# A change to a kernel

A Trainium2 kernel in raw Bass. Each change is traced through the code before it is run; then its result is given, and at the end why.

## The inputs

From the reference program:

~~~python
D_MODEL = 1024
BATCH = 1
SEQ = 256
DEPTH = 2
DEC_BATCH = 8
DEC_SEQ = 4
PAST_LEN = 1024
PAGE_SIZE = 128
HEAD_DIM = 64
N_HEADS = D_MODEL // HEAD_DIM
H_SB = N_HEADS // 2
H_MOBA = N_HEADS - H_SB
MOBA_BLOCK = 256
MOBA_TOPK = 3
NSA_HQ = N_HEADS
NSA_HKV = 4
NSA_GROUP = NSA_HQ // NSA_HKV
CMP_BLOCK = 32
CMP_STRIDE = 16
CMP_HIDDEN = 256
SLC_BLOCK = 64
SLC_TOPK = 16
WINDOW = 512
D_FF = ((8 * D_MODEL + 3 * 256 - 1) // (3 * 256)) * 256
ROPE_THETA = 10000.0
NORM_EPS = 1e-6
SB_QBLOCK = 128
GATHER_QBLOCK = 16
N_EVEN = (DEPTH + 1) // 2
N_ODD = DEPTH // 2
EVEN_IN = 3 * N_HEADS * HEAD_DIM
ODD_IN = NSA_HQ * HEAD_DIM + 6 * NSA_HKV * HEAD_DIM + 3 * NSA_HQ
NEG_BIG = -1e30
FORCE_SCORE = 1e9
kernel_name = 'hybrid_stickbreak_moba_nsa_step'
_drawn_inputs = setup_inputs
def setup_inputs(seed: int = 0) -> dict:
    key = jax.random.key(seed)
    ks = jax.random.split(key, 24)
    n_pages = PAST_LEN // PAGE_SIZE
    n_pool = (5 * DEC_BATCH * n_pages + 3) // 4
    win_eff = min(WINDOW, PAST_LEN)
    f32 = jnp.float32
    def nrm(k, shape, scale=1.0):
        return jax.random.normal(k, shape, f32) * scale
    def gain(k, shape):
        return 1.0 + 0.02 * jax.random.normal(k, shape, f32)
    page_table = jax.random.permutation(ks[0], n_pool)[:DEC_BATCH * n_pages].reshape(DEC_BATCH, n_pages).astype(jnp.int32)
    return {
        'x_prompt': nrm(ks[1], (BATCH, SEQ, D_MODEL)),
        'x_sample': nrm(ks[2], (DEC_BATCH, DEC_SEQ, D_MODEL)),
        'cache_kv0': nrm(ks[3], (N_EVEN, n_pool, PAGE_SIZE, 2, N_HEADS, HEAD_DIM)),
        'cache_kv1': nrm(ks[4], (N_ODD, n_pool, PAGE_SIZE, 4, NSA_HKV, HEAD_DIM)),
        'state_win': nrm(ks[5], (N_ODD, DEC_BATCH, win_eff, 2, NSA_HKV, HEAD_DIM)),
        'page_table': page_table,
        'g_mix0': gain(ks[6], (N_EVEN, D_MODEL)),
        'w_in0': nrm(ks[7], (N_EVEN, D_MODEL, EVEN_IN), D_MODEL ** -0.5),
        'g_q0': gain(ks[8], (N_EVEN, HEAD_DIM)),
        'g_k0': gain(ks[9], (N_EVEN, HEAD_DIM)),
        'w_out0': nrm(ks[10], (N_EVEN, N_HEADS * HEAD_DIM, D_MODEL), (N_HEADS * HEAD_DIM) ** -0.5),
        'g_mix1': gain(ks[11], (N_ODD, D_MODEL)),
        'w_in1': nrm(ks[12], (N_ODD, D_MODEL, ODD_IN), D_MODEL ** -0.5),
        'g_q1': gain(ks[13], (N_ODD, HEAD_DIM)),
        'g_k1': gain(ks[14], (N_ODD, 3, HEAD_DIM)),
        'cmp_pe': nrm(ks[15], (N_ODD, 2, CMP_BLOCK, HEAD_DIM), 0.1),
        'cmp_w1': nrm(ks[16], (N_ODD, 2, CMP_BLOCK * HEAD_DIM, CMP_HIDDEN), (CMP_BLOCK * HEAD_DIM) ** -0.5),
        'cmp_w2': nrm(ks[17], (N_ODD, 2, CMP_HIDDEN, HEAD_DIM), CMP_HIDDEN ** -0.5),
        'w_out1': nrm(ks[18], (N_ODD, NSA_HQ * HEAD_DIM, D_MODEL), (NSA_HQ * HEAD_DIM) ** -0.5),
        'g_ffn': gain(ks[19], (DEPTH, D_MODEL)),
        'w_gu': nrm(ks[20], (DEPTH, D_MODEL, 2 * D_FF), D_MODEL ** -0.5),
        'w_down': nrm(ks[21], (DEPTH, D_FF, D_MODEL), D_FF ** -0.5),
    }
def setup_inputs(seed=0):
    import zlib
    import numpy as np
    out = dict(_drawn_inputs(seed))
    spreads = {}
    factors = {'g_mix0': 2.722,
     'g_q0': 8.0,
     'g_k0': 5.224,
     'g_mix1': 2.819,
     'g_q1': 8.0,
     'g_k1': 4.141,
     'g_ffn': 2.985,
     'cmp_pe': 4.449}
    for name, (base, spread) in spreads.items():
        noise = np.random.default_rng([zlib.crc32(name.encode()), seed]).standard_normal(out[name].shape)
        drawn = base * np.exp(spread * noise) if base else spread * noise
        out[name] = __import__('jax').numpy.asarray(drawn.astype(out[name].dtype))
    for name, factor in factors.items():
        out[name] = (out[name] * factor).astype(out[name].dtype)
    return out
~~~

## The kernel

This version passes the check below. Parts that the changes do not touch are left out, as marked.

~~~python
from contextlib import ExitStack
import concourse.bass as bass
from concourse import mybir
import numpy as np
F32 = mybir.dt.float32
I32 = mybir.dt.int32
ALU = mybir.AluOpType
ACT = mybir.ActivationFunctionType
AX = mybir.AxisListType.X
P = 128
D = 1024
KD = D // P
TP, NB, NQ = 256, 8, 4
TS = NB * NQ
T = TP + TS
PAST, PAGE = 1024, 128
NPG = PAST // PAGE
HD, NH, NKV = 64, 16, 4
DFF = 2816
FT = DFF // P
# ... lines 21 to 30 left out
SC = HD ** -0.5
NEG = -1e30
WT = (P, P, TS)
SLOTS = 3
SLOTW = 4096
PCMP_BANKS = (0, 1, 6, 7)
GU_FIRST, GU_BODY = 2, SLOTS
SP_ITS = (FT // 2 - SLOTS) // SLOTS
# ... lines 39 to 44 stand in the diff
    c["mean"] = np.full((P, P), 1.0 / D)
    r = np.arange(P)
    same = (r[:, None] // 16 == r[None, :] // 16) & (r[:, None] % 4 == r[None, :] % 4)
    c["group"] = same * 1.0
    q = r[:, None]
    k = np.arange(P)[None, :]
    diag = np.where(k <= q, 0.0, NEG)
# ... lines 52 to 65 left out
    for name, per in (("0", 32), ("1", 64)):
        ok, past = [], []
        for g in range(NB * per // P):
            b = g * (P // per) + q // per
            ok.append((tok // NQ == b) & (tok % NQ <= q % NQ))
            past.append((tok // NQ == b) & (tok % NQ < q % NQ))
# ... lines 72 to 79 left out
    at, off = 0, {}
    for name, a in c.items():
        off[name] = (at, a.shape[1])
        at += a.shape[1]
    return np.ascontiguousarray(np.concatenate(list(c.values()), 1).astype(np.float32)), off
def trunk(nc, off, x_prompt, x_sample, cache_kv0, cache_kv1, state_win, page_table, w_in0, w_out0, w_in1, w_out1,
# ... lines 86 to 88 left out
    with ctx:
        def sb(name, cols, dt=F32, rows=P):
            return ctx.enter_context(nc.sbuf_tensor(name, [rows, cols], dt))
        def sem(name):
            return ctx.enter_context(nc.semaphore(name))
        hT = sb("hT", KD * T)[:].rearrange("p (k t) -> p k t", t=T)
        xT = sb("xT", KD * T)[:].rearrange("p (k t) -> p k t", t=T)
        oT = xT
        ring = sb("ring", SLOTS * SLOTW)[:].rearrange("p (s n) -> p s n", s=SLOTS)
        proj_t = sb("proj", 3 * N0)
        proj = proj_t[:].rearrange("p (t n) -> p t n", t=3)
# ... lines 100 to 103 left out
        qT = sb("qT", KD * T)[:].rearrange("p (k t) -> p k t", t=T)
        kT = sb("kT", KD * T)[:].rearrange("p (k t) -> p k t", t=T)
        x2T, sqT = qT, kT
        big = sb("big", 2 * 8 * 512)
        KT = big[:].rearrange("p (b i n) -> p b i n", b=2, i=8)
        actT = big[:, 0:FT * T].rearrange("p (f t) -> p f t", t=T)
        KC = big[:].rearrange("p (b i o n) -> p b i o n", b=2, i=8, o=8)
        XTp = big[:, 0:8 * P].rearrange("p (i o n) -> p i o n", i=8, o=8)
        PTp = big[:, 2048:4096].rearrange("p (b n) -> p b n", b=2)
        R = sb("rows", 4 * RW)[:].rearrange("p (r n) -> p r n", r=4)
        pq = sb("pq", 2944)
        qb0 = pq[:, 0:2048].rearrange("p (b i c) -> p b i c", b=NB, i=8)
        PT0 = pq[:, 0:2304].rearrange("p (y c n) -> p y c n", y=2, c=9)
        qb1 = pq[:, 0:1024].rearrange("p (b i c) -> p b i c", b=NB, i=2)
# ... lines 118 to 123 stand in the diff
        kcp = sb("kcp", NKV * NCP)[:].rearrange("p (h n) -> p h n", h=NKV)
        vcp = sb("vcp", KVW)
        w2 = sb("w2", 4 * HD)[:].rearrange("p (k h n) -> p k h n", k=2, h=2)
        ct = sb("ct", sum(n for _, n in off.values()))
        gc = sb("gc", 4 * KD)
        gr = sb("gr", 6 * HD)
        pec = sb("pec", 32)
        cb = sb("cb", 4)
        rt = sb("rt", 3)
        rst = R[:, 3, 0:T]
        smp_t = sb("smp", 2 * P)
        smp = smp_t[:].rearrange("p (b n) -> p b n", b=2)
        pages = sb("pages", NB * NPG, I32, 1)
# ... lines 137 to 142 left out
        ps = [ctx.enter_context(nc.psum_tensor(f"ps{i}", [P, 512], F32)) for i in range(8)]
# ... lines 144 to 148 left out
        def rep(ap, axis, n):
            a = ap.unsqueeze(axis)
            shape = list(a.shape)
            shape[axis] = n
            return a.broadcast_to(shape)
        s_page, s_x, s_first, s_const, s_kv, s_out, s_w1 = (sem(n) for n in ("s_page", "s_x", "s_first", "s_const", "s_kv", "s_out", "s_w1"))
        s_slot = [sem(f"s_slot{i}") for i in range(SLOTS)]
        s_half = [sem(f"s_half{i}") for i in range(SLOTS)]
        x_t, x_e, y_t, y_e = sem("x_turned"), sem("x_kept"), sem("y_turned"), sem("y_kept")
        n_sq = [sem(f"squares{i}") for i in range(4)]
        n_ps = [sem(f"meansq{i}") for i in range(4)]
        n_rc = [sem(f"recip{i}") for i in range(4)]
        n_rs = [sem(f"rstd{i}") for i in range(4)]
        n_x = [sem(f"normed{i}") for i in range(4)]
        L2 = range(2)
        in_p, in_e, in_q = ([sem(f"{n}{i}") for i in L2] for n in ("in_done", "in_kept", "in_sample_kept"))
        q_rc, q_rs, q_d = [sem(f"qk_recip{i}") for i in L2], [sem(f"qk_rstd{i}") for i in L2], [sem(f"roped{i}") for i in L2]
        t_p, t_e = [sem(f"qk_turned{i}") for i in L2], [sem(f"qk_kept{i}") for i in L2]
        a_s, a_g, a_m = [sem(f"pscores{i}") for i in L2], sem("psigmoids"), [sem(f"pmax{i}") for i in L2]
        a_e, a_w, a_t = [sem(f"pexp{i}") for i in L2], [sem(f"pweights{i}") for i in L2], [sem(f"pturned{i}") for i in L2]
        a_te, a_pv, a_oe = [sem(f"pkept{i}") for i in L2], [sem(f"pvdone{i}") for i in L2], [sem(f"pokept{i}") for i in L2]
        qb_z, qb_d = [sem(f"qb_zero{i}") for i in L2], [sem(f"qb_ready{i}") for i in L2]
        k_p, k_a, k_d = ([sem(f"{n}{i}") for i in range(3)] for n in ("k_turned", "k_kept_act", "k_kept_dve"))
        k_s, k_n = [sem(f"dscores{i}") for i in L2], [sem(f"dnew{i}") for i in L2]
        r_sg, r_ps = sem("dsigmoids"), [sem(f"scores_read{i}") for i in L2]
        r_m, r_e = [sem(f"dmax{i}") for i in L2], [sem(f"dexp{i}") for i in L2]
        r_w, r_t, r_te = [sem(f"dweights{i}") for i in L2], [sem(f"dturned{i}") for i in L2], [sem(f"dkept{i}") for i in L2]
        v_c, v_x = [sem(f"pv_chunk{i}") for i in L2], [sem(f"heads_picked{i}") for i in L2]
        v_t, v_e = [sem(f"o_turned{i}") for i in L2], [sem(f"o_kept{i}") for i in L2]
        i_m, i_e, i_w, i_p = sem("cmp_max"), sem("cmp_exp"), sem("cmp_probs"), sem("importance")
        i_r = sem("importance_read")
        c_b, c_be, c_h, c_he, c_w, c_we = (sem(n) for n in ("cmp_bias", "cmp_bias_kept", "cmp_hidden", "cmp_silu", "cmp_out", "cmp_kept"))
        p_h, p_he, p_w, p_we = (sem(n) for n in ("pcmp_hidden", "pcmp_silu", "pcmp_out", "pcmp_kept"))
        g_s, g_d, g_l, g_p = sem("gates_done"), sem("gates_stored"), sem("gates_rows"), sem("gates_prompt")
        o_p, o_e = [sem(f"out_done{i}") for i in L2], [sem(f"out_added{i}") for i in L2]
# ... lines 184 to 189 stand in the diff
        ROPED = ([(1, 512, 8, 0), (3, 1536, 8, 1)],
                 [(0, 0, 8, 2), (1, 512, 8, 2), (2, NQ1, 4, 3), (3, NQ1 + 2 * KVW, 4, 4), (4, NQ1 + 4 * KVW, 4, 5)])
        def full_chunks(l, pos):
            return sum(nin[l][n] == 512 for n in IN_ORDER[l][:pos + 1])
        w_in = [w_in0[0].rearrange("(k p) n -> p k n", p=P), w_in1[0].rearrange("(k p) n -> p k n", p=P)]
        w_out = [w_out0[0].rearrange("(k p) n -> p k n", p=P), w_out1[0].rearrange("(k p) n -> p k n", p=P)]
        w1_h = cmp_w1[0].rearrange("k (i p) n -> p k i n", p=P)
        plan = []
        for i, n in enumerate(IN_ORDER[0]):
            plan.append((("in", 0, n), in_p[0], 3 * (i + 1)))
        plan.insert(1, (("late",), None, 0))
        for cc in range(16):
            plan.append((("k0", cc), k_p[0], 8 * (cc + 1)))
            if cc in (2, 3):
                plan.append((("w1r", cc - 2), None, 0))
        steps, nc_steps = [], 0
        for bp in range(NB // 2):
            if bp % 2 == 0:
                steps.append(("turn", bp // 2))
            for quarter in range(4):
                steps.append(("v", bp, quarter))
                if 4 * bp + quarter >= 2:
                    for _ in range(4):
                        steps.append(("c", nc_steps))
                        nc_steps += 1
            steps.append(("pick", bp))
            if bp >= 1:
                steps.append(("back", bp - 1))
        steps += [("c", n) for n in range(nc_steps, 8 * (NB + 1))]
        steps.append(("back", 3))
        for step in steps:
            if step[0] == "v":
                plan.append((("v0", step[1], step[2]), v_c[0], 4 * step[1] + step[2] + 1))
            elif step[0] == "c" and step[1] % 8 == 0 and step[1] // 8 < NB:
                plan.append((("cmp", step[1] // 8), k_p[1], step[1] + 8))
        def ffn_plan(l):
            for n in range(2):
                plan.append((("out", l, n), o_p[l], 4 * (n + 1)))
# ... lines 228 to 234 stand in the diff
        for k in range(2):
            plan.append((("w1", k), p_h, 2 * (k + 1)))
        order = [("k1", 0), ("k1", 1)]
        for g in range(4):
            order += [("k1", 2 * g + 2)] if g < 3 else []
            order += [("v1", 2 * g - 2), ("v1", 2 * g - 1)] if g >= 1 else []
            order += [("k1", 2 * g + 3)] if g < 3 else []
        order += [("v1", 6), ("v1", 7)]
        for kind, b in order:
            plan.append(((kind, b),) + ((k_p[2], 6 * (b + 1)) if kind == "k1" else (v_c[1], 2 * (b // 2) + 2)))
        ffn_plan(1)
        place, landed, fill = {}, {}, [0] * SLOTS
        landed_half, fill_half = {}, [0] * SLOTS
        ringed = [e for e in plan if e[2]]
        def n_dmas(name):
            return {"k0": 4, "v0": 4, "gu": 2, "cmp": NPG, "k1": NPG // 2 + 1, "v1": NPG // 2 + 1}.get(name[0], 1)
        for i, e in enumerate(ringed):
            s = i % SLOTS
            fill[s] += 16 * n_dmas(e[0])
            place[e[0]], landed[e[0]] = s, fill[s]
            if e[0][0] in ("k1", "v1"):
                fill_half[s] += 16 * (NPG // 2)
                landed_half[e[0]] = fill_half[s]
        def take(eng, *name):
            s = place[name]
            eng.wait_ge(s_slot[s], landed[name])
# ... lines 261 to 266 stand in the diff
        def page_jobs1(slot, kind, b):
            c = cache_kv1[0].rearrange("g s kv h d -> g s kv (h d)")
            return [(slot[:, r * KVW:(r + 1) * KVW], (c, b, r, 2 + (kind == "v1"))) for r in range(NPG)]
        def kept_k1(eng, b, i):
            if b % 2 == 0 and i % 2 == 1:
                eng.wait_ge(k_d[2], 3 * (b // 2) + i // 2 + 1)
            else:
                eng.wait_ge(k_a[2], 9 * (b // 2) + (3 + i + 1 if b % 2 else i // 2 + 1))
        block = ctx.enter_context(nc.Block())
        @block.sync
        def _(sp):
            n_first = off["group"][0]
            sp.dma_start(ct[:, 0:n_first], consts[:, 0:n_first]).then_inc(s_first, 16)
            for t in range(2):
                sp.dma_start(proj[:, t, 0:D], x_prompt[0, t * P:(t + 1) * P, :]).then_inc(s_x, 16)
            sp.dma_start(proj[0:TS, 2, 0:D], x_sample.rearrange("b q d -> (b q) d")).then_inc(s_x, 16)
            sp.dma_start(gc[:], gcol).then_inc(s_first, 16)
            sp.dma_start(pages[:], page_table.rearrange("b n -> (b n)").unsqueeze(0)).then_inc(s_page, 16)
            def late_constants():
                sp.dma_start(ct[:, n_first:], consts[:, n_first:]).then_inc(s_const, 16)
                sp.dma_start(gr[:], grow).then_inc(s_const, 16)
                sp.dma_start(pec[:], pecol).then_inc(s_const, 16)
                sp.dma_start(w2[:, :, :, :], cmp_w2[0].rearrange("k (h p) n -> p k h n", p=P)).then_inc(s_const, 16)
            sp.wait_ge(s_page, 16)
            i = 0
            for name, _, _ in plan:
                kind = name[0]
                if kind == "gu" and SLOTS <= name[2] < SLOTS + SP_ITS * SLOTS:
                    l, n = name[1:]
                    if n == SLOTS:
                        w = w_gu[l].rearrange("(k p) n -> p k n", p=P)
                        with sp.Fori(0, SP_ITS) as it:
                            for m in range(SLOTS):
                                s = (i + m) % SLOTS
                                sp.wait_ge(u_p[l], 2 * SLOTS * it + 2 * (m + 1))
                                d = ring[:, s, :].rearrange("p (k n) -> p k n", k=8)
                                for j in range(2):
                                    sp.dma_start(d[:, :, j * 256:(j + 1) * 256],
                                                 w[:, :, bass.ds(SLOTS * 256 * it + (j * DFF + (SLOTS + m) * 256), 256)]
# ... lines 306 to 311 left out
                if kind == "w1r":
                    if name[1] == 0:
                        sp.wait_ge(t_p[0], 12)
                        sp.wait_ge(s_kv, 48)
                        for t in range(3):
                            sp.dma_start(proj[:, t, 0:8 * CH].rearrange("p (i n) -> p i n", n=CH),
                                         w1_h[:, t // 2, 8 * (t % 2):8 * (t % 2) + 8, :]).then_inc(s_w1, 16)
                    else:
                        sp.wait_ge(a_pv[0], NH)
                        for t in range(2):
                            sp.dma_start(proj[:, t, 8 * CH:12 * CH].rearrange("p (i n) -> p i n", n=CH),
# ... lines 323 to 330 stand in the diff
                if kind == "in":
                    l, n = name[1:]
                    w = nin[l][n]
                    jobs = [(slot[:, 0:8 * w].rearrange("p (k n) -> p k n", k=8), w_in[l][:, :, n * 512:n * 512 + w])]
                elif kind == "out":
                    l, n = name[1:]
                    jobs = [(slot.rearrange("p (k n) -> p k n", k=8), w_out[l][:, :, n * 512:(n + 1) * 512])]
                elif kind == "gu":
# ... lines 339 to 343 left out
                elif kind == "down":
# ... lines 345 to 348 left out
                elif kind in ("k0", "v0"):
# ... lines 350 to 357 left out
                elif kind == "cmp":
                    c = cache_kv1[0].rearrange("g s (two kv) h d -> g s two (kv h d)", two=2)
                    jobs = [(slot[:, r * 512:(r + 1) * 512], (c, name[1], r, 0)) for r in range(NPG)]
                elif kind in ("k1", "v1"):
                    b, v = name[1], int(kind == "v1")
                    jobs = page_jobs1(slot, kind, b)[:NPG // 2]
                    jobs.append((slot[:, NPG * KVW:(NPG + NWB) * KVW].rearrange("p (r n) -> p r n", r=NWB),
# ... lines 365 to 368 left out
                for dst, src in jobs:
                    if isinstance(src, tuple):
                        c, b, pg, part = src
                        src = c[page(sp, b, pg), :, part, :].rearrange("g s n -> (g s) n")
                    sp.dma_start(dst, src).then_inc(s_slot[s], 16)
        @block.tensor
        def _(pe):
            mm = nc.tensor.matmul
# ... lines 377 to 386 left out
            def mean_rows(i):
                pe.wait_ge(n_sq[i], KD)
# ... lines 389 to 395 left out
            def mean_cols(i):
                pe.wait_ge(n_sq[i], KD)
# ... lines 398 to 400 left out
            def project_in(l):
                for i, n in enumerate(IN_ORDER[l]):
                    w = nin[l][n]
                    src = take(pe, "in", l, n)[:, 0:8 * w].rearrange("p (k n) -> p k n", k=8)
# ... lines 405 to 424 left out
            def turn_qk(l, lo, hi):
# ... lines 426 to 438 left out
                if hi < 11 or l == 0:
                    pe.wait_ge(t_e[l], hi)
            def prompt0():
                def scores(h):
# ... lines 443 to 449 left out
                    mm(ps[h % 2][:, P:3 * P], q[:, P:2 * P], k[:, 0:2 * P], start=True, stop=True).then_inc(a_s[0], 1)
# ... lines 451 to 457 left out
                def values(h):
# ... lines 459 to 464 left out
                    mm(o[:, P:2 * P], proj[:, 1, v:v + HD], PTp[:, h % 2, 256:384], start=False, stop=True).then_inc(a_pv[0], 1)
# ... lines 466 to 474 left out
            def decode_k0():
                pe.wait_ge(qb_d[0], 1)
                for cc in range(17):
                    if cc < 16:
                        src = take(pe, "k0", cc)
# ... lines 480 to 517 left out
            def turn_weights0(g):
                pe.wait_ge(r_w[0], 2 * (g + 1))
                for i in range(6):
# ... lines 521 to 524 left out
                    for c in range(c0, min(c0 + 4, 9)):
                        w = P if c < 8 else TS
                        last = turn(ps[7][0:w, (c - c0) * P:(c - c0 + 1) * P], R[:, 3 * y, c * P:c * P + w])
                    last.then_inc(r_t[0], 1)
                pe.wait_ge(r_te[0], 6 * (g + 1))
            def values0(bp, quarter):
                if quarter == 0 and bp >= 1:
                    pe.wait_ge(v_x[0], bp)
                src = take(pe, "v0", bp, quarter)
                for r in range(2):
                    c = quarter * 2 + r
                    for b2 in range(2):
                        q = 32 * (2 * (bp % 2) + b2)
                        for y in range(2):
                            lo = b2 * 64 + y * 32
                            a = (b2 * 2 + r) * D + y * 512
                            last = mm(ps[5][lo:lo + 32, :], PT0[:, y, c, q:q + 32], src[:, a:a + 512], start=c == 0, stop=False)
                if quarter == 3:
                    for b2 in range(2):
                        q = 32 * (2 * (bp % 2) + b2)
                        for y in range(2):
                            lo = b2 * 64 + y * 32
                            last = mm(ps[5][lo:lo + 32, :], PT0[0:TS, y, 8, q:q + 32],
                                      proj[0:TS, 2, 2 * D + y * 512:2 * D + (y + 1) * 512], start=False, stop=True)
                last.then_inc(v_c[0], 1)
            def project_out(l):
                for n in range(2):
                    src = take(pe, "out", l, n).rearrange("p (k n) -> p k n", k=8)
                    for j in range(4):
# ... lines 554 to 556 left out
                        for k in range(KD):
                            last = mm(ps[4 + j][:, 0:T], src[:, k, j * P:(j + 1) * P], oT[:, k, :], start=k == 0, stop=k == KD - 1)
                        last.then_inc(o_p[l], 1)
            def ffn(l):
                def gate_up(n, it=0):
                    slot = place[("gu", l, n)]
                    pe.wait_ge(s_slot[slot], 32 * it + landed[("gu", l, n)])
                    src = ring[:, slot, :].rearrange("p (k n) -> p k n", k=8)
                    for j in range(2):
                        f = 2 * n + j
                        if f >= 3:
                            pe.wait_ge(u_u[l], 2 * GU_BODY * it + f - 2)
                        for y in range(2):
                            for k in range(KD):
                                if f == 0 and y == 0:
                                    pe.wait_ge(n_x[2 * l + 1], k + 1)
                                last = mm(ps[2 * (f % 3) + y][:, 0:T], src[:, k, y * 256 + j * P:y * 256 + (j + 1) * P],
                                          x2T[:, k, :], start=k == 0, stop=k == KD - 1)
                        last.then_inc(u_p[l], 1)
                        if f == 0:
                            mean_cols(2 * l + 1)
                for n in range(GU_FIRST):
                    gate_up(n)
# ... lines 580 to 595 stand in the diff
                if b >= 1:
                    pe.wait_ge(c_we, 2 * b)
                for par in range(2):
                    for kp in range(2):
                        for hf in range(2):
                            h = 2 * kp + par
                            last = mm(ps[6][par * 64:par * 64 + 64, kp * NCS:(kp + 1) * NCS], w2[:, 0, hf, :],
                                      hid[:, hf, h * NCS:(h + 1) * NCS], start=hf == 0, stop=hf == 1)
                last.then_inc(c_w, 1)
            def second_v(b):
                pe.wait_ge(c_he, 4 * b + 4)
                pe.wait_ge(c_we, 2 * b + 1)
                for h in range(NKV):
                    for hf in range(2):
                        last = mm(ps[6][0:NCS, P + h * HD:P + (h + 1) * HD], hid[:, hf, h * NCS:(h + 1) * NCS], w2[:, 1, hf, :],
# ... lines 611 to 613 left out
            def compress(n):
                bb, i = n // 8, n % 8
                if n == 0:
# ... lines 617 to 619 left out
                    for j in range(4):
                        last = mm(ps[0][:, j:j + 1], pew[:, j * P:(j + 1) * P], C("mean", 0, 1), start=True, stop=True)
                    last.then_inc(c_b, 1)
                    pe.wait_ge(c_be, 1)
                if bb < NB:
                    if i == 0:
                        cmp_src[0] = take(pe, "cmp", bb)
# ... lines 627 to 634 left out
                if bb >= 1:
# ... lines 636 to 643 left out
                    for o in range(8 * (i % 2), 8 * (i % 2) + 8):
                        last = mm(ps[j % 2][:, 0:NKV * NCS], w1r(j // 2, o)[:, (j % 2) * P:(j % 2 + 1) * P],
# ... lines 646 to 655 left out
            def compress_prompt():
                for k in range(2):
# ... lines 658 to 660 left out
                    src = take(pe, "w1", k).rearrange("p (i n) -> p i n", i=16)
# ... lines 662 to 726 left out
            def compressed_and_new(g):
                if g >= 1:
                    pe.wait_ge(r_ps[1], g)
                for b2 in range(2):
                    b, lo = 2 * g + b2, 64 * b2
# ... lines 732 to 754 left out
            def importance(g):
# ... lines 756 to 758 left out
                mm(ps[4][:, 0:64], C("group"), R[:, 2, (g % 2) * 256:(g % 2) * 256 + 64], start=True, stop=True).then_inc(i_p, 1)
            def turn_weights1(g):
# ... lines 761 to 763 left out
                for i in range(4):
# ... lines 765 to 767 left out
                    if i < 3:
                        for c in range(4):
                            j = 4 * i + c
                            src = R[:, 0, j * P:(j + 1) * P] if j < 8 else R[:, 1, (j - 8) * P:(j - 7) * P]
                            last = turn(bank[:, c * P:(c + 1) * P], src)
                    else:
                        turn(bank[0:TS, 0:P], R[:, 0, PAST:PAST + TS])
                        turn(bank[0:TS, P:2 * P], R[:, 1, WIN:WIN + TS])
                        a = (g % 2) * 256 + 128
                        last = turn(bank[0:NCS, 2 * P:3 * P], R[:, 2, a:a + NCS])
                    last.then_inc(r_t[1], 1)
            def values1(g):
# ... lines 780 to 782 left out
                src = [take(pe, "v1", 2 * g + b2) for b2 in range(2)]
                o = [ps[5][64 * b2:64 * b2 + 64, 0:KVW] for b2 in range(2)]
                for j in range(12):
                    for b2 in range(2):
                        mm(o[b2], PT1[:, j, 64 * b2:64 * b2 + 64], src[b2][:, j * KVW:(j + 1) * KVW], start=j == 0, stop=False)
                for br in range(2):
                    v = NQ1 + (3 + 2 * br) * KVW
                    for b2 in range(2):
                        mm(o[b2], PT1[0:TS, 12 + br, 64 * b2:64 * b2 + 64], proj[0:TS, 2, v:v + KVW], start=False, stop=False)
                for b2 in range(2):
                    mm(o[b2], PT1[0:NCS, 14, 64 * b2:64 * b2 + 64], vc[0:NCS, 2 * g + b2, :],
# ... lines 794 to 801 left out
            for step in steps:
                if step[0] == "turn":
                    turn_weights0(step[1])
                elif step[0] == "v":
                    values0(*step[1:])
                elif step[0] == "back":
                    turn_o(0, step[1])
                elif step[0] == "c":
                    compress(step[1])
            pe.wait_ge(a_oe[0], 8)
            pe.wait_ge(v_e[0], 4)
# ... lines 813 to 819 stand in the diff
            turn_qk(1, 0, 6)
            pe.wait_ge(q_d[1], 9)
            turn_qk(1, 6, 8)
            compress_prompt()
            prompt1()
            pe.wait_ge(a_oe[1], 8)
            pe.wait_ge(qb_d[1], 1)
            compressed_and_new(0)
            for b in range(2):
                src = take(pe, "k1", b)
                for i in range(6):
                    turn_k1(src, b, i)
            importance(0)
            for g in range(4):
                if g < 3:
                    src = take(pe, "k1", 2 * g + 2)
                for i in range(6):
                    scores_k1(g, i)
                    if g < 3:
                        if g >= 1 and i == 0:
                            pe.wait_ge(r_te[1], 4 * g)
                        turn_k1(src, 2 * g + 2, i)
                if g >= 1:
                    values1(g - 1)
                if g < 3:
                    compressed_and_new(g + 1)
                    src = take(pe, "k1", 2 * g + 3)
                    for i in range(6):
                        turn_k1(src, 2 * g + 3, i)
# ... lines 849 to 858 left out
            pe.wait_ge(d_e[1], KD)
            for t in range(3):
                for j in range(2):
                    for i in range(4):
                        last = turn(ps[2 * t + j][0:WT[t], i * P:(i + 1) * P], hT[:, 4 * j + i, t * P:t * P + WT[t]])
                    last.then_inc(y_t, 1)
        @block.scalar
        def _(act):
# ... lines 867 to 869 left out
            for t in range(3):
                for j in range(2):
                    act.wait_ge(x_t, 2 * t + j + 1)
                    v = ps[2 * t + j][:, :].rearrange("p (i n) -> p i n", i=4)
                    copy(hT[:, 4 * j:4 * j + 4, t * P:t * P + WT[t]], v[:, :, 0:WT[t]]).then_inc(x_e, 1)
            def squares(i, ready):
                for k in range(KD):
                    act.wait_ge(ready, k + 1 if i else 6)
                    f(sqT[:, k, :], hT[:, k, :], ACT.Square).then_inc(n_sq[i], 1)
            def project_in(l):
# ... lines 880 to 890 left out
                for i, n in enumerate(IN_ORDER[l]):
                    w = nin[l][n]
                    b = (i % 2) * 3
                    for t in range(2):
                        act.wait_ge(in_p[l], 3 * i + t + 1)
                        f(proj[:, t, n * 512:n * 512 + w], ps[b + t][:, 0:w], ACT.Copy, scale=rt[:, t:t + 1]).then_inc(in_e[l], 1)
                    act.wait_ge(in_p[l], 3 * i + 3)
                    if w == 512:
# ... lines 899 to 901 left out
                        f(smp[:, full % 2, :], ps[b + 2][:, 0:P], ACT.Copy, scale=rt[:, 2:3]).then_inc(in_e[l], 1)
                    else:
                        f(proj[0:TS, 2, n * 512:n * 512 + w], ps[b + 2][0:TS, 0:w], ACT.Copy, scale=rt[0:TS, 2:3]).then_inc(in_e[l], 1)
# ... lines 905 to 941 left out
            def prompt0():
                def probs(h):
                    b = h % 2
                    act.wait_ge(a_s[0], h + 1)
                    if h < 8:
# ... lines 947 to 949 left out
                        f(R[:, 1, b * 384:b * 384 + 384], ps[b][:, 0:384], ACT.Sigmoid, scale=-SC).then_inc(a_g, 1)
                    else:
                        act.wait_ge(a_m[0], h - 7)
                        for t, (lo, hi) in enumerate(((0, 128), (128, 384))):
                            last = f(R[:, 1, b * 384 + lo:b * 384 + hi], R[:, 0, b * 384 + lo:b * 384 + hi], ACT.Exp,
                                     scale=SC, bias=st[:, 8 * b + 2 + t:8 * b + 3 + t], accum_out=st[:, 8 * b + 4 + t:8 * b + 5 + t])
# ... lines 956 to 1012 left out
            def ffn(l):
                act.wait_ge(n_rc[2 * l + 1], 1)
                f(rst, R[:, 3, T:2 * T], ACT.Sqrt).then_inc(n_rs[2 * l + 1], 1)
                def silu(j, it=0):
                    a = (j % 2) * T
                    act.wait_ge(u_g[l], 2 * it + j + 1)
                    if j >= 2:
                        act.wait_ge(u_e[l], 2 * it + j - 1)
                    f(R[:, 1, a:a + T], R[:, 0, a:a + T], ACT.Silu).then_inc(u_a[l], 1)
# ... lines 1022 to 1143 left out
            for t in range(3):
                for j in range(2):
                    act.wait_ge(y_t, 2 * t + j + 1)
                    if t == 0 and j == 0:
                        act.wait_ge(s_kv, 48 + 16 * 5 + 16 * NB)
                    copy(proj[0:WT[t], t, j * 512:(j + 1) * 512], ps[2 * t + j][0:WT[t], :]).then_inc(y_e, 1)
        @block.vector
        def _(dve):
            v = nc.vector
            chained = [0]
            def link(ins):
                chained[0] += 1
                ins.then_inc(ch, 1)
                dve.wait_ge(ch, chained[0])
            tt, ts = v.tensor_tensor, v.tensor_scalar
# ... lines 1159 to 1162 left out
            def norm_cols(i):
                dve.wait_ge(n_ps[i], 1)
                link(ts(R[:, 3, T:2 * T], ps[7][:, 0:T], EPS, None, ALU.add))
                v.reciprocal(R[:, 3, T:2 * T], R[:, 3, T:2 * T]).then_inc(n_rc[i], 1)
                dve.wait_ge(n_rs[i], 1)
            def norm_rope(l):
                A, B = R[:, 0, 0:512], R[:, 1, 0:512]
                h0 = 0
                for gi, (n, c, H, g) in enumerate(ROPED[l]):
# ... lines 1172 to 1187 left out
                    for t in range(3):
# ... lines 1189 to 1198 left out
                        tt(X, a, b, ALU.add).then_inc(q_d[l], 1)
                        dve.wait_ge(q_d[l], 3 * gi + t + 1)
                    h0 += H
            def prompt0():
# ... lines 1203 to 1209 left out
                def first(h):
# ... lines 1211 to 1218 left out
                def second(h):
                    b, S, K, W, E = views(h)
                    if h < 8:
# ... lines 1222 to 1234 left out
                        tt(W[:, 128:384], S[:, 128:384], E[:, 130:386], ALU.mult).then_inc(a_w[0], 1)
# ... lines 1236 to 1253 left out
            def drop_least(vals, n, neg):
                link(v.tensor_reduce(st[:, 42:43], vals, AX, ALU.min))
                link(v.scalar_tensor_tensor(st[:, 60:60 + n], vals, st[:, 42:43], C("rank", 0, n), ALU.is_le, ALU.mult))
                link(v.reduce_max(st[:, 43:44], st[:, 60:60 + n], AX))
                link(ts(neg, st[:, 60:60 + n], st[:, 43:44], NEG, ALU.is_ge, ALU.mult))
            def rows0(g):
                dve.wait_ge(k_s[0], 64 * (g + 1))
                dve.wait_ge(k_n[0], g + 1)
                S, E = R[:, 3, :], R[:, 2, :]
                for j in range(2):
                    last = v.reduce_sum(st[:, 48 + 2 * j:50 + 2 * j], ps[2 + j][:, :].rearrange("p (n k) -> p n k", n=2), AX)
                link(last)
# ... lines 1266 to 1268 left out
                for j in range(4):
                    ts(S[:, j * 256:(j + 1) * 256], ps[2 + j // 2][:, (j % 2) * 256:(j % 2 + 1) * 256], st[:, 76 + j:77 + j],
                       None, ALU.add)
                dve.wait_ge(r_sg, g + 1)
                tt(S[:, PAST:PAST + TS], ps[4][:, 32:64], C("newneg0", g * TS, (g + 1) * TS), ALU.add).then_inc(r_ps[0], 1)
                dve.wait_ge(r_ps[0], g + 1)
                link(v.reduce_max(st[:, 44:45], S[:, 0:PAST + TS], AX))
                ts(st[:, 40:41], st[:, 44:45], -SC, None, ALU.mult).then_inc(r_m[0], 1)
                G, K = R[:, 0, :], R[:, 1, :]
                n = PAST + TS
                v.memset(E[:, n:n + 1], 1.0)
                link(tt(K[:, PAST:n], K[:, PAST:n], C("newnot", g * TS, (g + 1) * TS), ALU.max))
                v.tensor_tensor_scan(E[:, 0:n][:, ::-1], K[:, 0:n][:, ::-1], zero.broadcast_to([P, n]), 1.0, ALU.mult, ALU.max)
                link(tt(G[:, PAST:n], G[:, PAST:n], C("newpast", g * TS, (g + 1) * TS), ALU.mult))
                tt(G[:, 0:n], G[:, 0:n], E[:, 1:n + 1], ALU.mult).then_inc(r_w[0], 1)
                dve.wait_ge(r_e[0], g + 1)
                link(v.reciprocal(st[:, 45:46], st[:, 41:42]))
                ts(S[:, 0:n], S[:, 0:n], st[:, 45:46], None, ALU.mult).then_inc(r_w[0], 1)
            def pick(l, i):
# ... lines 1288 to 1291 left out
                A = R[:, 2, 512:512 + H * HD]
                link(tt(A.rearrange("p (h d) -> p h d", h=H), ps[5][:, 0:H * HD].rearrange("p (h d) -> p h d", h=H),
                        rep(C(f"head{l}"), 2, HD), ALU.mult))
                v.reduce_sum(osm[:, i % 2, :], A.rearrange("p (h d) -> p d h", h=H), AX).then_inc(v_x[l], 1)
            def project_out(l):
                for i in range(KD):
                    dve.wait_ge(o_p[l], i + 1)
                    tt(hT[:, i, :], hT[:, i, :], ps[4 + i % 4][:, 0:T], ALU.add).then_inc(o_e[l], 1)
            def ffn(l):
                norm_cols(2 * l + 1)
                def scale(j, it=0):
                    a, more = (j % 2) * T, 2 * GU_BODY * it
                    dve.wait_ge(u_p[l], more + j + 1)
                    if j >= 2:
                        dve.wait_ge(u_a[l], more + j - 1)
                        dve.wait_ge(u_e[l], more + j - 1)
                    tt(R[:, 0, a:a + T], ps[2 * (j % 3)][:, 0:T], rst, ALU.mult).then_inc(u_g[l], 1)
# ... lines 1309 to 1321 stand in the diff
                    dve.wait_ge(c_b, 1)
                    ts(cb[:, :], ps[0][:, 0:4], float(D), None, ALU.mult).then_inc(c_be, 1)
                if bb < NB and i < 4:
                    dve.wait_ge(k_p[1], 8 * bb + 2 * i + 2)
                    if bb >= 2:
                        dve.wait_ge(c_h, 4 * (bb - 1))
                    x = ps[3][:, :].rearrange("p (n o r) -> p o n r", o=8, r=2)
# ... lines 1329 to 1336 left out
                last_step = n == 8 * (NB + 1) - 1
# ... lines 1338 to 1341 left out
            def prompt1():
# ... lines 1343 to 1346 left out
                for t in range(2):
                    gv = gates[:, t, :].rearrange("p (h r) -> p h r", r=3)
                    for j, br in enumerate(GATE_ORDER):
# ... lines 1350 to 1353 left out
                link(last)
                def views(h):
                    W, b = R[:, h % 3, :], 24 * (h % 3)
# ... lines 1357 to 1359 left out
                def first(h):
# ... lines 1361 to 1365 left out
                    tt(W[:, 0:384], A[:, 0:384], C("causal"), ALU.add)
                    tt(W[:, 384:768], B[:, 0:384], C("causal"), ALU.add)
                    link(tt(W[:, 768:798], A[:, 384:414], C("cmpcausal"), ALU.add))
                    for x, lo, hi, step in parts:
                        last = v.reduce_max(st[:, b + lo:b + hi:step], x, AX)
                    link(last)
                    ts(st[:, b + 6:b + 12], st[:, b:b + 6], -SC, None, ALU.mult).then_inc(a_m[1], 1)
                def second(h):
# ... lines 1374 to 1414 left out
            def rows1(g):
# ... lines 1416 to 1426 left out
                tt(W[:, WIN:WIN + TS], ps[3][:, 96:128], new, ALU.add).then_inc(r_ps[1], 1)
# ... lines 1428 to 1438 left out
            for k in range(KD):
                ts(xT[:, k, :], hT[:, k, :], gc[:, k:k + 1], None, ALU.mult).then_inc(n_x[0], 1)
# ... lines 1441 to 1475 left out
        def _(pool):
            flat_state = state_win[0].rearrange("b w two h d -> b w (two h d)")
            flat_win = win_sample[0].rearrange("b w two h d -> b w (two h d)")
            pool.memset(pq[:], 0.0).then_inc(qb_z[0], 1)
# ... lines 1480 to 1493 left out
            def gate_up(l):
                with pool.Fori(0, FT // 2) as it:
                    for j in range(2):
                        a = j * T
                        pool.wait_ge(u_a[l], 2 * it + j + 1)
                        pool.wait_ge(u_u[l], 2 * it + j + 1)
                        nc.gpsimd.tensor_tensor(big[:, bass.ds(2 * T * it + a, T)], R[:, 1, a:a + T], R[:, 2, a:a + T],
                                                ALU.mult).then_inc(u_e[l], 1)
# ... lines 1502 to 1506 left out
            for t in range(2):
                pool.dma_start(kv[t], proj[:, t, D:N0]).then_inc(s_kv, 16)
            pool.dma_start(kv0_sample[0].rearrange("b q two h d -> (b q) (two h d)"), proj[0:TS, 2, D:N0]).then_inc(s_kv, 16)
# ... lines 1510 to 1522 left out
            for i in range(16):
                for k in range(2):
# ... lines 1525 to 1532 left out
                    nc.gpsimd.tensor_tensor(acc, acc, smp_t[:, 0:CH], ALU.add).then_inc(c_a if (i, k) == (15, 1) else pch, 1)
# ... lines 1534 to 1537 left out
            nc.gpsimd.memset(pq[:, 0:1024], 0.0).then_inc(qb_z[1], 1)
# ... lines 1539 to 1542 left out
            for t in range(2):
                rows = slice(t * P, (t + 1) * P)
                pool.dma_start(kv1_prompt[0, 0, rows].rearrange("p k h d -> p (k h d)"), proj[:, t, NQ1:NQ1 + 4 * KVW]).then_inc(s_kv, 16)
                pool.dma_start(win_prompt[0, 0, rows].rearrange("p k h d -> p (k h d)"), proj[:, t, NQ1 + 4 * KVW:NQ1 + 6 * KVW]).then_inc(s_kv, 16)
            pool.dma_start(kv1_sample[0].rearrange("b q k h d -> (b q) (k h d)"), proj[0:TS, 2, NQ1:NQ1 + 4 * KVW]).then_inc(s_kv, 16)
            for b in range(NB):
                pool.dma_start(flat_win[b, WIN - NQ:WIN, :], proj[b * NQ:(b + 1) * NQ, 2, NQ1 + 4 * KVW:NQ1 + 6 * KVW]).then_inc(s_kv, 16)
# ... lines 1550 to 1553 left out
            pool.wait_ge(g_d, 16 * NB)
# ... lines 1555 to 1566 left out
            for i, (name, _, _) in enumerate(ringed):
                if name[0] not in ("k1", "v1"):
                    continue
                _, freed, value = ringed[i - SLOTS]
                pool.wait_ge(freed, value)
                for dst, (c, b, pg, part) in page_jobs1(ring[:, i % SLOTS, :], *name)[NPG // 2:]:
                    pool.dma_start(dst, c[page(pool, b, pg), :, part, :].rearrange("g s n -> (g s) n")).then_inc(s_half[i % SLOTS], 16)
# ... lines 1574 to 1581 left out
            pool.wait_ge(s_out, 16 * (NB + 3))
            pool.wait_ge(s_kv, 48 + 16 * 5 + 16 * NB)
# ... lines 1584 to 1587 left out
def kernel(**inputs):
# ... lines 1589 to 1600 left out
    args = [nc.dram_tensor("in_" + n, a.shape, mybir.dt.from_np(a.dtype), kind="ExternalInput").ap() for n, a in arrays.items()]
    args += [nc.dram_tensor(f"out_{i}", s, F32, kind="ExternalOutput").ap() for i, s in enumerate(_OUTS)]
    args.append(nc.dram_tensor("gate_scratch", (NB, NH, NQ, 3), F32, kind="Internal").ap())
# ... lines 1604 to 1606 left out
~~~

## The check

Each version is built for the chip and then run in the instruction-level simulator with its race detector on. The run must end, and the outputs must be finite and agree with the reference within bounds. A version can fail by a data race, a semaphore race, a deadlock, NaN or inf, wrong values, a read of memory that it has not written, or a refusal by the build. The simulator fills memory that was never written with NaN and refuses most reads of bytes that still belong to an earlier tile.

## Change 1, to the kernel above

~~~diff
--- before.py
+++ after.py
@@ -39,6 +39,9 @@
 GU_ITS = (FT // 2 - GU_FIRST) // GU_BODY
 RW = 1060
 GATE_ORDER = (1, 2, 0)
+DOWN_ORDER = ((1, 5, 2, 3, 7, 6, 4), (1, 2, 4, 5, 6, 7, 3), (1, 2, 4, 5, 6, 7, 3), (1, 2, 5, 6, 7, 3, 4))
+DOWN_SUMS = {5: 0, 6: 1, 7: 2, 3: 3}
+HK, HT = FT // 2, T // 2
 def constants():
     c = {}
     c["ident"] = np.eye(P)
@@ -118,6 +121,9 @@
         PT1 = pq[:, 1024:2944].rearrange("p (j n) -> p j n", j=15)
         pew = pq[:, 2304:2304 + 2 * CH]
         hid = pq[:, 2304:2304 + 2 * 252].rearrange("p (j n) -> p j n", j=2)
+        dsum = proj_t[:, 0:4 * HK * P].rearrange("p (i k n) -> p i k n", i=4, k=HK)
+        tsum = [big[:, FT * T:FT * T + HK * HT], proj_t[:, 5632:5632 + HK * HT], pq[:, 0:HK * HT], proj_t[:, 7216:7216 + HK * HT]]
+        tsum = [x.rearrange("p (k n) -> p k n", k=HK) for x in tsum]
         hidp = pq[:, 2304:2304 + 4 * 60].rearrange("p (j n) -> p j n", j=4)
         kc = sb("kc", NB * 2 * NCS)[:].rearrange("p (b i n) -> p b i n", b=NB, i=2)
         vc = sb("vc", NB * KVW)[:].rearrange("p (b n) -> p b n", b=NB)
@@ -184,6 +190,7 @@
         u_p, u_g, u_u, u_a, u_e = ([sem(f"{n}{i}") for i in L2] for n in ("gu_done", "g_scaled", "u_scaled", "silu_done", "act_kept"))
         c_a = sem("pe_times_w1")
         d_p, d_e = [sem(f"down_done{i}") for i in L2], [sem(f"down_added{i}") for i in L2]
+        d_w, d_x = [sem(f"down_weights_summed{i}") for i in L2], [sem(f"act_summed{i}") for i in L2]
         ch, pch = sem("vector_chain"), sem("pool_chain")
         nin = [[min(512, n - c) for c in range(0, n, 512)] for n in (N0, N1)]
         IN_ORDER = ([1, 3, 0, 2, 4, 5], [0, 1, 2, 3, 5, 4])
@@ -228,7 +235,9 @@
             for n in range(FT // 2):
                 plan.append((("gu", l, n), u_p[l], 2 * (n + 1)))
             for n in range(8):
-                plan.append((("down", l, n), d_p[l], n + 1))
+                last = (1, 2)[n % 2], (1, 4)[n % 2]
+                done = max(DOWN_ORDER[n // 2].index(x) for x in last) + 1
+                plan.append((("down", l, n), d_p[l], 7 * (n // 2) + done))
         ffn_plan(0)
         for i, n in enumerate(IN_ORDER[1]):
             plan.append((("in", 1, n), in_p[1], 3 * (i + 1)))
@@ -261,6 +270,14 @@
             if name in landed_half:
                 eng.wait_ge(s_half[s], landed_half[name])
             return ring[:, s, :]
+        def down_weights(eng, l, cg):
+            s = [take(eng, "down", l, 2 * cg + kh)[:, 0:HK * 256].rearrange("p (k n) -> p k n", k=HK) for kh in range(2)]
+            q = {(j, kh): s[kh][:, :, j * P:(j + 1) * P] for j in range(2) for kh in range(2)}
+            return {1: q[0, 0], 2: q[0, 1], 4: q[1, 1], 0: q[1, 0],
+                    5: dsum[:, 0], 6: dsum[:, 1], 7: dsum[:, 2], 3: dsum[:, 3]}
+        def down_out(cg):
+            b = ((2, 3, 6), (4, 5, 7))[cg % 2]
+            return {x: ps[b[n // 3]][:, (n % 3) * HT:(n % 3 + 1) * HT] for n, x in enumerate(DOWN_ORDER[cg])}
         def page(eng, b, pg):
             return bass.ds(eng.value_load(pages[0:1, b * NPG + pg:b * NPG + pg + 1], min_val=0,
                                           max_val=cache_kv0.shape[1] - 1), 1)
@@ -323,8 +340,10 @@
                                          w1_h[:, 1, 8 + 4 * t:12 + 4 * t, :]).then_inc(s_w1, 16)
                     continue
                 if i >= SLOTS:
-                    _, freed, value = ringed[i - SLOTS]
+                    before, freed, value = ringed[i - SLOTS]
                     sp.wait_ge(freed, value)
+                    if before[0] == "down":
+                        sp.wait_ge(d_w[before[1]], 4 * (before[2] // 2 + 1))
                 s = i % SLOTS
                 slot = ring[:, s, :]
                 i += 1
@@ -580,16 +599,29 @@
                 with pe.Fori(0, GU_ITS) as it:
                     for n in range(GU_FIRST, GU_FIRST + GU_BODY):
                         gate_up(n, it)
-                pe.wait_ge(u_e[l], FT)
-                for n in range(8):
-                    cg, kh = n // 2, n % 2
-                    src = take(pe, "down", l, n)[:, 0:11 * 256].rearrange("p (k n) -> p k n", k=11)
-                    if cg >= 2 and kh == 0:
-                        pe.wait_ge(d_e[l], 2 * (cg - 1))
-                    for j in range(2):
-                        for k in range(11):
-                            last = mm(ps[(cg % 2) * 2 + j][:, 0:T], src[:, k, j * P:(j + 1) * P], actT[:, kh * 11 + k, :],
-                                      start=kh == 0 and k == 0, stop=kh == 1 and k == 10)
+                for cg in range(4):
+                    down(l, cg)
+            def down(l, cg):
+                lhs, out = down_weights(pe, l, cg), down_out(cg)
+                act = [[actT[:, kh * HK:(kh + 1) * HK, t * HT:(t + 1) * HT] for t in range(2)] for kh in range(2)]
+                rhs = {1: act[0][0], 2: act[1][0], 3: act[1][1], 4: tsum[3], 5: tsum[0], 6: tsum[1], 7: tsum[2]}
+                need_t = {5: 1, 7: 6, 6: 6, 4: 7}
+                if cg == 0:
+                    pe.wait_ge(u_u[l], 20)
+                    pe.wait_ge(u_e[l], HK)
+                elif cg == 1:
+                    pe.wait_ge(u_u[l], FT)
+                else:
+                    pe.wait_ge(d_e[l], 2 * (cg - 1))
+                for x in DOWN_ORDER[cg]:
+                    if x in DOWN_SUMS:
+                        pe.wait_ge(d_w[l], 4 * cg + DOWN_SUMS[x] + 1)
+                    if x in need_t and cg == 0:
+                        pe.wait_ge(d_x[l], need_t[x])
+                    for k in range(HK):
+                        if cg == 0 and x == 2 and k in (0, HK - 1):
+                            pe.wait_ge(u_e[l], FT - 1 if k == 0 else FT)
+                        last = mm(out[x], lhs[x][:, k, :], rhs[x][:, k, :], start=k == 0, stop=k == HK - 1)
                     last.then_inc(d_p[l], 1)
             def second_k(b):
                 pe.wait_ge(c_he, 4 * b + 2)
@@ -813,7 +845,7 @@
             pe.wait_ge(c_we, 2 * NB)
             project_out(0)
             ffn(0)
-            pe.wait_ge(d_e[0], 5)
+            pe.wait_ge(d_e[0], 6)
             project_in(1)
             pe.wait_ge(in_e[1], 3 * len(nin[1]))
             pe.wait_ge(q_d[1], 6)
@@ -1309,13 +1341,69 @@
                     tt(R[:, 2, a:a + T], ps[2 * (j % 3) + 1][:, 0:T], rst, ALU.mult).then_inc(u_u[l], 1)
                 for j in range(2 * GU_FIRST):
                     scale(j)
-                with dve.Fori(0, GU_ITS) as it:
+                with dve.Fori(0, GU_ITS - 1) as it:
                     for j in range(2 * GU_FIRST, 2 * (GU_FIRST + GU_BODY)):
                         scale(j, it)
-                for i in range(KD):
-                    cg, j = i // 2, i % 2
-                    dve.wait_ge(d_p[l], 2 * (cg + 1))
-                    tt(hT[:, i, :], hT[:, i, :], ps[(cg % 2) * 2 + j][:, 0:T], ALU.add).then_inc(d_e[l], 1)
+                act = [[actT[:, kh * HK:(kh + 1) * HK, t * HT:(t + 1) * HT] for t in range(2)] for kh in range(2)]
+                def sum_act(lo, hi):
+                    a = [[x[:, lo:hi, :] for x in row] for row in act]
+                    t = [x[:, lo:hi, :] for x in tsum]
+                    dve.wait_ge(u_e[l], HK + hi)
+                    tt(t[2], a[1][1], a[0][1], ALU.subtract).then_inc(d_x[l], 1)
+                    tt(t[1], a[1][1], t[0], ALU.subtract).then_inc(d_x[l], 1)
+                    dve.wait_ge(d_x[l], 3 if lo == 0 else 6)
+                    tt(t[3], a[1][0], t[1], ALU.subtract).then_inc(d_x[l], 1)
+                def sum_weights(cg):
+                    w = down_weights(dve, l, cg)
+                    ops = ((5, w[0], w[4], ALU.add), (6, w[5], w[1], ALU.subtract), (7, w[1], w[0], ALU.subtract),
+                           (3, w[2], w[6], ALU.subtract))
+                    for n, (x, a, b, op) in enumerate(ops):
+                        if cg >= 1:
+                            dve.wait_ge(d_p[l], 7 * (cg - 1) + DOWN_ORDER[cg - 1].index(x) + 1)
+                        if x in (6, 3):
+                            dve.wait_ge(d_w[l], 4 * cg + n - (0 if x == 6 else 1))
+                        tt(w[x], a, b, op).then_inc(d_w[l], 1)
+                def add_down(cg):
+                    m, last = down_out(cg), DOWN_ORDER[cg][-1]
+                    u2, u3, u4 = (R[:, r, 576:576 + HT] for r in range(3))
+                    h0a, h0b = hT[:, 2 * cg, 0:HT], hT[:, 2 * cg, HT:T]
+                    h1, h1a, h1b = hT[:, 2 * cg + 1, :], hT[:, 2 * cg + 1, 0:HT], hT[:, 2 * cg + 1, HT:T]
+                    h1 = h1.rearrange("p (t n) -> p t n", t=2)
+                    dve.wait_ge(d_p[l], 7 * cg + 3)
+                    v.tensor_copy(u2, m[1])
+                    link(tt(h0a, h0a, m[1], ALU.add))
+                    tt(h0a, h0a, m[2], ALU.add)
+                    dve.wait_ge(d_p[l], 7 * cg + 6)
+                    link(tt(u2, u2, m[6], ALU.add))
+                    tt(u4, u2, m[5], ALU.add)
+                    tt(u3, u2, m[7], ALU.add)
+                    link(tt(h1b, h1b, m[5], ALU.add))
+                    tt(h0b, h0b, u4, ALU.add)
+                    link(tt(h1, h1, rep(u3, 1, 2), ALU.add))
+                    if last == 3:
+                        dve.wait_ge(d_p[l], 7 * cg + 7)
+                        tt(h0b, h0b, m[3], ALU.add).then_inc(d_e[l], 1)
+                    else:
+                        tt(h0b, h0b, m[3], ALU.add).then_inc(d_e[l], 1)
+                        dve.wait_ge(d_p[l], 7 * cg + 7)
+                    tt(h1a, h1a, m[4], ALU.add).then_inc(d_e[l], 1)
+                for j in range(16, FT):
+                    scale(j)
+                    if j == 17:
+                        dve.wait_ge(u_e[l], HK)
+                        if l == 1:
+                            dve.wait_ge(s_kv, 48 + 16 * 5 + 16 * NB)
+                        tt(tsum[0], act[0][1], act[0][0], ALU.subtract).then_inc(d_x[l], 1)
+                        dve.wait_ge(d_x[l], 1)
+                    elif j == 19:
+                        sum_act(0, 7)
+                    elif j == 20:
+                        sum_weights(0)
+                sum_act(7, HK)
+                for cg in range(4):
+                    if cg < 3:
+                        sum_weights(cg + 1)
+                    add_down(cg)
             def compress(n):
                 bb, i = n // 8, n % 8
                 if n == 0:
~~~

### Trace

1. Inventory, in diff order.
 - Constants `DOWN_ORDER`, `DOWN_SUMS`, `HK`=11, `HT`=144.
 - Views: `dsum` is `proj_t` 0:5632. `tsum` lies in `big` 6336:7920, `proj_t` 5632:7216, `pq` 0:1584 and `proj_t` 7216:8800.
 - Semaphores `d_w`, `d_x`, two each.
 - Plan: new release values for the `down` slots.
 - Helpers `down_weights` and `down_out`; even cg uses banks 2,3,6, odd cg 4,5,7.
 - SP: an extra wait on `d_w`.
 - PE: seven products per cg, and `wait_ge(d_e[0], 6)` in place of 5.
 - DVE: loop trips reduced to `GU_ITS - 1`, scales 16 to 21 unrolled, `sum_act`, `sum_weights`, `add_down`.

2. Bounds. `proj_t` has 3*3072 = 9216 columns against 8800 used. `big` has 8192 against 7920. `pq` has 2944 against 1584. The scratch `R[:, r, 576:720]` sits past the 2T = 576 columns used by scaling and inside RW = 1060. Three outputs per bank take 432 of 512 fp32 columns. The printed semaphores come to about 150, below the 256 on the core, of which some are reserved.

3. Algebra. With A11=w1, A12=w2, A21=w0, A22=w4: w5=A21+A22, w6=w5-A11, w7=A11-A21, w3=A12-w6. On the activations: t0=B12-B11, t1=B22-t0, t2=B22-B12, t3=B21-t1. Then u2=m1+m6, u4=u2+m5, u3=u2+m7. The outputs are C11=m1+m2, C12=u4+m3, C21=u3+m4 and C22=u3+m5. `add_down` adds exactly these: `rep(u3, 1, 2)` covers both halves of h1, and m5 goes only to h1b. The sign of t3 matches the plus in `tt(h1a, h1a, m[4], ALU.add)`.

4. DVE scaling loop. GU_ITS = 3, so two trips cover j = 4..15; the unrolled part covers 16..21 with `it=0`. The waits are `u_p` ≥ j+1, continuous with trip 1, whose last is 6+9+1 = 16. No chunk is lost.

5. Can `sum_act` block itself? At j==17 the wait is `u_e` ≥ 11. At j==19 it is 18, which needs activations 0..17, whose `u_g` and `u_u` are already out. The second call waits for 22 after scale(21). `d_x` runs 1; 2,3,4; 5,6,7. PE needs 1 for x=5, 6 for x=7 and x=6, and 7 for x=4. Each value implies complete halves, and t1 reads t0 only after `wait_ge(d_x[l], 1)`.

6. Direct reads of `actT` on PE: x=1 uses rows 0..10 after `u_e` ≥ 11. x=2 uses rows 11..20 after 21 and row 21 after 22. Later products inherit 22.

7. Weight sums. `d_w` is 4cg+1 for w5, 4cg+2 for w6, +3 for w7, +4 for w3. The internal waits are n=1 → 4cg+1 (w5 landed) and n=3 → 4cg+2 (w6 landed). Overwriting for the next cg waits on `DOWN_ORDER[cg - 1].index(x) + 1`, the PE read of that same sum. Both hazards close.

8. Ring. down0 takes the slot of gu8 (`u_p` 18), down1 that of gu9 (20), down2 that of gu10 (22). Scales up to 20 have run before `sum_weights(0)`, and PE at f=19 needs only `u_u` 18, so no cycle forms. For even n, `last` is (1,1) and done = 1. For odd n it is (2,4): 7 for cg0, 3 for cg1 and cg2, 7 for cg3. The other reader, DVE, is covered by `sp.wait_ge(d_w[before[1]], 4 * (before[2] // 2 + 1))`. The first three `in` loads of layer 1 also see a `down` entry as `before`, so they are covered.

9. Deadlock across engines. `sum_weights(1)` needs `d_p` 6, and cg0 on PE needs no `d_e`. `sum_weights(2)` needs up to 14; cg1 needs `u_u` 22 and `d_w` up to 8, given by `sum_weights(1)`, but no `d_e`. `sum_weights(3)` needs 21; cg2 needs `d_e` 2, given by `add_down(0)`. cg3 needs `d_e` 4, given by `add_down(1)`, issued before `sum_weights(3)`. The loads agree: down4 needs `d_p` 7, down5 needs 8 and `d_w` 8. The chain advances.

10. PSUM. cg0 writes banks 2 and 3, last used by f=19; `u_u` 20 closes that. cg1 writes 4 and 5, last used by f=20; `u_u` 22 closes that. Bank 7 was read by `norm_cols` before any scaling. Within a cg, DVE reads the first bank after three products and the second after six, while PE is in another bank. The Trainium skill's PSUM page says a start clears bits over the bank, not data. The groups follow one another, so finished products stay. Each DVE add has only one PSUM input, as that page requires.

11. DVE chaining in `add_down`. The copy to u2 precedes a `link`, so the u2 add is safe. u4 and u3 precede the link on h1b. The unlinked h0b add precedes the link on h1, so `m[3]` is added to settled data. At the first `d_e` of a cg, column 2cg is final; at the second, 2cg+1 is. A consumer waiting for k+1 is right, and PE's final `wait_ge(d_e[1], KD)` gets 8.

12. Layer change. project_in(1) starts in banks 0,1,2; `d_e` 6 covers cg2's bank 2. Does i=1 in banks 3,4,5 meet cg3's reads? It needs inputs that depend on all of `hT`. The exact waits are left out, but complete sums require `add_down(3)`.

13. `proj_t` ownership. In layer 0, SP waited `s_kv` 48 before `w1r`, and the last PE reads precede `u_p`. In layer 1, `dve.wait_ge(s_kv, 48 + 16 * 5 + 16 * NB)` comes before any overwrite. Later ACT writes to proj follow `in_p` or `y_t`, after PE's last product. `big` 6336:7920 lies outside `actT`.

14. `pq` 0:1584 in layer 0: PT0 reads precede `u_p`. Pool also runs `memset(pq[:, 0:1024], 0.0)` for `qb_z[1]`. If it is issued before `gate_up(0)`, `u_e` 18 orders it against `tsum[2]`, assuming completion also holds across the cores. If it follows `gate_up(0)` without a wait on the down products, it would overlap tsum[2]. The neighbouring lines 1534 to 1537 and 1539 to 1542 are left out, so no fault can be charged. In layer 1 no later writer of `pq` is printed.

15. Weighing: no certain fault is found. The riskiest new access is `tsum[2]` in `pq` beside Pool's memset, whose position is unseen. The riskiest printed one is the ring refill, closed by SP's `d_w` wait. A pass is expected, with a data race as the main alternative.

Verdict before the run: it passes the check (chance of passing: 75 in 100).

### Result

The version passed the check. It also gave the right result on a Trainium2 chip.

## Why change 1 passed

A near version failed with a data race:

~~~text
RaceCondition: Single-core race (core 0)
READ(big) without proper synchronization with prior op WRITE(big) which is Pool instruction #147, but this READ is only synchronized with Pool instructions through #146.
Prior Instruction I-13970 :  PL TensorTensor out=[dt.float32@big_set:R[Pool_tmp_13975][[8192, 128], [1, 288]]] in=[dt.float32@rows_set+1348:[[4240, 128], [1, 288]], dt.float32@rows_set+2408:[[4240, 128], [1, 288]]] op=AluOpType.mult  update:S[act_kept0]++1
[cut]
~~~

From that version to this one (the hunks that bear on the fault; 2 others are left out):

~~~diff
--- before.py
+++ after.py
@@ -623,6 +620,6 @@
                         pe.wait_ge(d_x[l], need_t[x])
                     for k in range(HK):
-                        if cg == 0 and x == 2 and k == HK - 1:
-                            pe.wait_ge(u_e[l], FT)
+                        if cg == 0 and x == 2 and k in (0, HK - 1):
+                            pe.wait_ge(u_e[l], FT - 1 if k == 0 else FT)
                         last = mm(out[x], lhs[x][:, k, :], rhs[x][:, k, :], start=k == 0, stop=k == HK - 1)
                     last.then_inc(d_p[l], 1)
~~~

The tightest place is product x=2 of `down(l, 0)`: its step k reads row 11+k of `actT`, which Pool fills one row per `act_kept` increment. Row r needs `u_e` ≥ r+1. Now `pe.wait_ge(u_e[l], FT - 1 if k == 0 else FT)` gives 21 before rows 11..20 and 22 before row 21.

The near version waited only at `k == HK - 1`. Its PE first waited for `u_e` ≥ 11. It then inherited more through x=5: `d_w` ≥ 1 comes from `sum_weights(0)`, issued after `scale(20)`, whose own wait is `u_e` ≥ 19. Rows 11..18 (k=0..7) were thus ordered, but rows 19 and 20 (k=8, 9) were not.

The message names a write of `big` by a Pool multiply that updates `act_kept0`, with the read ordered only through the preceding Pool instruction. It does not name the reader. The likely pair is PE's k=8 read of row 19 against the 20th multiply, exactly one past the inherited 19. The rule comes from the code's counts and the message: before each row is read, the count known from a direct wait or inherited through other engines' semaphores must reach that row's count.

The trace in hindsight. The forecast was right. Step 6 decided it: it gives 21 before rows 11..20 and 22 for row 21, the bound the near version lacked. It did not work out that only 19 would be inherited without that wait, and step 15 ranked other accesses as riskiest.

Step 8 is false in "PE at f=19 needs only `u_u` 18": the wait is f-2 = 17. The absence of a cycle stands. The other numbers recount correctly.

Steps 12 and 14 rested partly on left-out lines. The simulator pass settles their doubts for that run: cg3's banks against `project_in(1)`, and the `pq` memset against `tsum[2]`. Step 14's assumption about cores gets no proof for the chip beyond one right result.

To carry over. When a consumer starts reading a buffer before its producer's whole loop has finished, compute for each read step the producer count it needs, and compare it with both the direct wait and the count inherited through other engines' semaphores.
